# A change to a kernel

A Trainium2 kernel in Tile. Each change is traced through the code before it is run; then its result is given, and at the end why.

## The inputs

From the reference program:

~~~python
D_MODEL = 1024
BATCH = 1
SEQ = 256
DEPTH = 2
HEAD_DIM = 64
CONV_CH = 256
CONV_WIDTH = 31
NSA_HEADS = 8
NSA_KV_HEADS = 2
NSA_GROUP = NSA_HEADS // NSA_KV_HEADS
NSA_DIM = NSA_HEADS * HEAD_DIM
NSA_KV_DIM = NSA_KV_HEADS * HEAD_DIM
CMP_BLOCK = 32
CMP_STRIDE = 16
SEL_BLOCK = 64
SEL_TOP = 16
WIN = 512
FORCE_SCORE = 1e4
DIL_PAIRS = ((128, 1), (512, 4), (2048, 16))
DIL_HEADS = 4
DIL_GROUP_DIM = DIL_HEADS * HEAD_DIM
D_FF = 2816
FFN_CONV_WIDTH = 3
ROPE_THETA = 10000.0
NORM_EPS = 1e-6
Q_BLOCK = 128
ATTN_SCALE = HEAD_DIM ** -0.5
NEG_INF = -1e30
MIX_DIM = CONV_CH + NSA_DIM + DIL_GROUP_DIM
IN_WIDTHS = (CONV_CH, CONV_CH, NSA_DIM, NSA_KV_DIM, NSA_KV_DIM, NSA_KV_DIM, NSA_KV_DIM, NSA_KV_DIM, NSA_KV_DIM, 3 * NSA_HEADS, 3 * DIL_GROUP_DIM, 3 * DIL_GROUP_DIM, 3 * DIL_GROUP_DIM)
IN_DIM = 2 * CONV_CH + NSA_DIM + 6 * NSA_KV_DIM + 3 * NSA_HEADS + 9 * DIL_GROUP_DIM
kernel_name = "hymba_conv_nsa_dilated_hybrid"
~~~

The reference program's inputs, by name, type and shape:

~~~text
x: float32 [1, 256, 1024]
positions: int32 [1, 256]
attn_norm: float32 [2, 1024]
w_in: float32 [2, 1024, 4120]
conv_dw: float32 [2, 31, 256]
conv_dw_b: float32 [2, 256]
conv_ln_g: float32 [2, 256]
conv_ln_b: float32 [2, 256]
conv_pw: float32 [2, 256, 256]
conv_pw_b: float32 [2, 256]
nsa_q_norm: float32 [2, 64]
nsa_k_norm: float32 [2, 64]
cmp_k_pos: float32 [2, 32, 64]
cmp_k_w1: float32 [2, 2048, 64]
cmp_k_w2: float32 [2, 64, 64]
cmp_v_pos: float32 [2, 32, 64]
cmp_v_w1: float32 [2, 2048, 64]
cmp_v_w2: float32 [2, 64, 64]
dil_q_norm: float32 [2, 64]
dil_k_norm: float32 [2, 64]
w_out: float32 [2, 1024, 1024]
ffn_norm: float32 [2, 1024]
w_up: float32 [2, 1024, 5632]
ffn_dw: float32 [2, 3, 5632]
ffn_dw_b: float32 [2, 5632]
w_down: float32 [2, 2816, 1024]
~~~

## The kernel

This version passes the check below.

~~~python
from contextlib import ExitStack
import numpy as np
import concourse.bacc as _bacc
import concourse.bass as bass
import concourse.tile as tile
from concourse import mybir
from concourse._compat import with_exitstack
from concourse.bass_utils import run_bass_kernel_spmd
from concourse.masks import make_identity
F32 = mybir.dt.float32
F32R = mybir.dt.float32r
I32 = mybir.dt.int32
AF = mybir.ActivationFunctionType
ALU = mybir.AluOpType
AX = mybir.AxisListType
P = 128
D = 1024
KT = D // P
S = 256
NT = S // P
L = 2
FF = 2816
NF = FF // P
EPS = 1e-6
BIG = 1e30
TAPS = 31
MAGIC = float(0x5F3759DF)
ROUND = 12582912.0
TWO_PI = 6.283185307179586
PI_CLAMP = 3.1415925
IN_CHUNKS = []
IN_CHUNKS.append(("a", list(range(1280, 1792))))
IN_CHUNKS.append(("a0", list(range(1024, 1280)) + list(range(1792, 1816))))
IN_CHUNKS.append(("b", list(range(512, 1024))))
for _b in range(2):
    IN_CHUNKS.append((f"c{_b}", list(range(_b * P, _b * P + P)) + list(range(256 + _b * P, 256 + _b * P + P))))
for _j in range(2):
    for _n, _o in (("q", 1816), ("k", 2584), ("v", 3352)):
        IN_CHUNKS.append((f"d{_n}{_j}", [_o + g * 256 + _j * P + i for g in range(3) for i in range(P)]))
OUT_ORDER = (2, 3, 4, 5, 6, 0, 1, 7)
PIECE = 1024
def piece_list():
    out = []
    for l in range(L):
        for name, cols in IN_CHUNKS:
            nk = 4 if len(cols) == 256 else 2
            for h in range(KT // nk):
                out.append((l, name, h, nk * len(cols)))
            if name == "a0":
                out += [(l, "w1", 0, PIECE), (l, "w1", 1, PIECE)]
        for i in range(KT):
            out.append((l, "out", i, PIECE))
        for f in range(NF):
            out += [(l, "up", 2 * f, PIECE), (l, "up", 2 * f + 1, PIECE)]
        for i in range(NF):
            out.append((l, "down", i, PIECE))
    return out
PIECES = piece_list()
OFFSETS = np.concatenate([[0], np.cumsum([P * n for *_, n in PIECES])]).tolist()
NPF = 2 * TAPS + 8 + 32 + 512 + 128
NFF = NF * 8
def _rows(w, k0, nk):
    return w[k0 * P:(k0 + nk) * P].reshape(nk, P, -1).transpose(1, 0, 2)
def lay_stream(w_in, w1k, w1v, w_out, w_up, w_down):
    flat = np.empty((OFFSETS[-1],), np.float32)
    chunks = dict(IN_CHUNKS)
    for i, (l, name, h, n) in enumerate(PIECES):
        dst = flat[OFFSETS[i]:OFFSETS[i + 1]].reshape(P, n)
        if name == "w1":
            dst.reshape(P, 16, 64)[...] = (w1k, w1v)[h][l].reshape(16, P, 64).transpose(1, 0, 2)
        elif name == "out":
            dst[...] = _rows(w_out[l], OUT_ORDER[h], 1)[:, 0]
        elif name == "up":
            f, k = divmod(h, 2)
            v = dst.reshape(P, 4, 2, P)
            v[:, :, 0] = _rows(w_up[l][:, f * P:(f + 1) * P], 4 * k, 4)
            v[:, :, 1] = _rows(w_up[l][:, FF + f * P:FF + (f + 1) * P], 4 * k, 4)
        elif name == "down":
            dst[...] = _rows(w_down[l], h, 1)[:, 0]
        else:
            cols = chunks[name]
            nk = n // len(cols)
            dst.reshape(P, nk, len(cols))[...] = _rows(w_in[l][:, cols], h * nk, nk)
    return flat
def lay_features(i):
    out = np.zeros((L, P, NFF + NPF), np.float32)
    for l in range(L):
        c = 0
        def put(a):
            nonlocal c
            a = a.reshape(a.shape[0], -1)
            out[l, :a.shape[0], c:c + a.shape[1]] = a
            c += a.shape[1]
        taps = i["ffn_dw"][l].reshape(3, 2, NF, P)
        bias = i["ffn_dw_b"][l].reshape(1, 2, NF, P)
        put(np.concatenate([taps, bias]).transpose(3, 2, 1, 0))
        put(i["conv_dw"][l].reshape(TAPS, 2, P).transpose(2, 1, 0))
        for n in ("conv_dw_b", "conv_ln_g", "conv_ln_b", "conv_pw_b"):
            put(i[n][l].reshape(2, P).T)
        for n in ("cmp_k_pos", "cmp_v_pos"):
            put(i[n][l].reshape(16, P).T)
        put(_rows(i["conv_pw"][l], 0, 2))
        put(np.concatenate([i["cmp_k_w2"][l], i["cmp_v_w2"][l]], axis=1))
    return out
def constants():
    il = np.arange(P)[:, None]
    jl = np.arange(P)[None, :]
    causal = np.where(jl <= il, 0.0, BIG)
    zero = np.zeros((P, P))
    parts = [zero, causal, zero]
    for g, (w, r) in enumerate(((128, 1), (512, 4), (2048, 16))):
        far = P + il - jl
        parts.append(np.where((far <= w) & (far % r == 0), 0.0, BIG))
        near = il - jl
        parts.append(np.where((near >= 0) & (near % r == 0), 0.0, BIG))
    end = 16 * np.arange(16)[None, :] + 31
    seen = [end <= t * P + il for t in range(NT)]
    parts += [np.where(s, 0.0, BIG) for s in seen]
    parts += [s.astype(np.float64) for s in seen]
    head = (np.arange(P)[:, None] // 16 == np.arange(4)[None, :]).astype(np.float64)
    parts.append(head)
    half = 32
    freq = np.power(np.float32(10000.0), -np.arange(half, dtype=np.float32) / np.float32(half)).astype(np.float32)
    parts.append(np.broadcast_to(freq[None, :], (P, half)))
    return np.concatenate([np.asarray(p, np.float32) for p in parts], axis=1)
RAW_BUFS = 4
W_BUFS = 6
AHEAD = 4
CONST_N = 9 * P + 4 * 16 + 4
def inv_two_pi_parts():
    from fractions import Fraction
    digits = Fraction(15915494309189533576888376337251436203445964574046, 10 ** 50)
    out = []
    for j in range(1, 5):
        scale = Fraction(2) ** (12 * j + 2)
        q = int(digits * scale)
        p = Fraction(q, 1) / scale
        out.append(float(p))
        digits -= p
    return out
@with_exitstack
def tile_hybrid_trunk(ctx, tc, x_in, pos_in, stream, feats, gains, norms, const_in, out):
    nc = tc.nc
    cp = ctx.enter_context(tc.tile_pool(name="cp", bufs=1))
    wp = ctx.enter_context(tc.tile_pool(name="wp", bufs=3))
    sp = ctx.enter_context(tc.tile_pool(name="sp", bufs=2))
    ps = ctx.enter_context(tc.tile_pool(name="ps", bufs=1, space=bass.MemoryType.PSUM))
    def mm_bank(nm):
        return ps.tile([P, 512], F32, tag="mm", name=nm, bufs=3)
    def tp_bank(nm):
        return ps.tile([P, 512], F32, tag="tp", name=nm, bufs=2)
    def sc_bank(nm):
        return ps.tile([P, 1024], F32, tag="sc", name=nm, bufs=1)
    def o_bank(nm):
        return ps.tile([P, 512], F32, tag="o", name=nm, bufs=1)
    def copy_act(o, i, **kw):
        nc.scalar.activation(out=o, in_=i, func=AF.Copy, **kw)
    def tt(o, a, b, op):
        nc.vector.tensor_tensor(out=o, in0=a, in1=b, op=op)
    def ts(o, a, s1, s2, op0, op1=None, eng=None):
        e = eng or nc.vector
        if op1 is None:
            e.tensor_scalar(out=o, in0=a, scalar1=s1, scalar2=None, op0=op0)
        else:
            e.tensor_scalar(out=o, in0=a, scalar1=s1, scalar2=s2, op0=op0, op1=op1)
    def stt(o, a, s, b, op0, op1):
        nc.vector.scalar_tensor_tensor(out=o, in0=a, scalar=s, in1=b, op0=op0, op1=op1)
    x_sb = [cp.tile([P, D], F32, name=f"x{t}") for t in range(NT)]
    def load_x(t):
        for h in range(2):
            nc.sync.dma_start(x_sb[t][:, h * 512:(h + 1) * 512], x_in[0, t * P:(t + 1) * P, h * 512:(h + 1) * 512])
    pos_i = cp.tile([P, 3], I32, name="pos_i")
    nc.vector.memset(pos_i, 0)
    for t in range(NT):
        nc.sync.dma_start(pos_i[:, t:t + 1], pos_in[0, t * P:(t + 1) * P].rearrange("(p o) -> p o", o=1))
    for g in range(2):
        nc.sync.dma_start(
            pos_i[g * 16:g * 16 + 15, 2:3],
            pos_in[0, 31:S:16].rearrange("(c s) -> c s", s=1),
        )
    freq = cp.tile([P, 32], F32, name="freq")
    nc.sync.dma_start(freq, const_in[:, CONST_N:CONST_N + 32])
    load_x(0)
    gain_tiles = {}
    def load_gain(i):
        g = sp.tile([P, D], F32, tag="gain", name=f"gain{i}", bufs=1)
        nc.sync.dma_start(g, norms[i:i + 1, :].broadcast_to([P, D]))
        gain_tiles[i] = g
    ident = cp.tile([P, P], F32, name="ident")
    make_identity(nc, ident)
    load_gain(0)
    load_x(1)
    emitted = {}
    state = {"next": 0}
    def emit_piece():
        i = state["next"]
        l, name, h, n = PIECES[i]
        raw = wp.tile([P, PIECE], F32, tag="raw", name=f"raw{i}", bufs=RAW_BUFS)
        nc.sync.dma_start(raw[:, :n], stream[OFFSETS[i]:OFFSETS[i] + P * n].rearrange("(p n) -> p n", p=P))
        if name == "w1":
            emitted[i] = raw
        else:
            hi = wp.tile([P, PIECE], F32R, tag="whi", name=f"whi{i}", bufs=W_BUFS)
            lo = wp.tile([P, PIECE], F32R, tag="wlo", name=f"wlo{i}", bufs=W_BUFS)
            step = 512 if i < 4 else PIECE
            for a in range(0, n, step):
                b = min(n, a + step)
                copy_act(hi[:, a:b], raw[:, a:b])
                tt(lo[:, a:b], raw[:, a:b], hi[:, a:b].bitcast(F32), ALU.subtract)
            emitted[i] = (hi, lo)
        state["next"] += 1
    cursor = {"i": 0}
    def take(name):
        i = cursor["i"]
        assert PIECES[i][1] == name, (PIECES[i], name)
        while state["next"] < min(len(PIECES), i + 1 + AHEAD):
            emit_piece()
        cursor["i"] += 1
        return emitted.pop(i)
    def rsqrt_into(y, a, shape, nm):
        h = sp.tile(shape, F32, tag="nwh", name=f"nwh{nm}", bufs=2)
        t = sp.tile(shape, F32, tag="nwt", name=f"nwt{nm}", bufs=2)
        ts(y.bitcast(I32), a.bitcast(I32), -0.5, MAGIC, ALU.mult, ALU.add)
        ts(h, a, -0.5, None, ALU.mult)
        one = shape[1] == 1
        for _ in range(3):
            if one:
                ts(t, y, y, h, ALU.mult, ALU.mult)
                ts(y, t, 1.5, y, ALU.add, ALU.mult)
            else:
                tt(t, y, y, ALU.mult)
                tt(t, t, h, ALU.mult)
                stt(y, t, 1.5, y, ALU.add, ALU.mult)
    xT_hi = cp.tile([P, KT, S], F32R, name="xT_hi")
    xT_lo = cp.tile([P, KT, S], F32R, name="xT_lo")
    def norm_tile(t, gi, nm):
        x = x_sb[t]
        g = gain_tiles[gi]
        ss = sp.tile([P, 2], F32, tag="ss", name=f"ss{nm}", bufs=2)
        xn = sp.tile([P, D], F32, tag="xn", name=f"xn{nm}", bufs=1)
        for h in range(2):
            sl = slice(h * 512, h * 512 + 512)
            nc.scalar.activation(out=xn[:, sl], in_=x[:, sl], func=AF.Square, accum_out=ss[:, h:h + 1])
        a = sp.tile([P, 1], F32, tag="na", name=f"na{nm}", bufs=2)
        ts(a, ss[:, 0:1], ss[:, 1:2], 1.0 / D, ALU.add, ALU.mult)
        ts(a, a, EPS, None, ALU.add)
        r = sp.tile([P, 1], F32, tag="nr", name=f"nr{nm}", bufs=2)
        rsqrt_into(r, a, [P, 1], nm)
        for h in range(2):
            sl = slice(h * 512, h * 512 + 512)
            stt(xn[:, sl], x[:, sl], r, g[:, sl], ALU.mult, ALU.mult)
            tp = tp_bank(f"tpx{nm}{h}")
            for k in range(4):
                nc.tensor.transpose(tp[:, k * P:(k + 1) * P], xn[:, h * 512 + k * P:h * 512 + (k + 1) * P], ident)
            tv = tp.rearrange("p (k c) -> p k c", k=4)
            hi = xT_hi[:, h * 4:h * 4 + 4, t * P:(t + 1) * P]
            lo = xT_lo[:, h * 4:h * 4 + 4, t * P:(t + 1) * P]
            copy_act(hi, tv)
            tt(lo, tv, hi.bitcast(F32), ALU.subtract)
    cos_t = cp.tile([P, 3, 32], F32, name="cos_t")
    sin_t = cp.tile([P, 3, 32], F32, name="sin_t")
    with tc.tile_pool(name="trig", bufs=1) as tr:
        pos_f = tr.tile([P, 3], F32, name="pos_f")
        nc.vector.tensor_copy(pos_f, pos_i)
        ang = tr.tile([P, 3, 32], F32, name="ang")
        tt(ang, pos_f.unsqueeze(2).broadcast_to([P, 3, 32]), freq.unsqueeze(1).broadcast_to([P, 3, 32]), ALU.mult)
        sp2 = tr.tile([P, 2, 96], F32, name="sp2")
        ang2 = ang.rearrange("p a b -> p (a b)")
        ts(sp2[:, 0, :].bitcast(I32), ang2.bitcast(I32), -4096, None, ALU.bitwise_and)
        tt(sp2[:, 1, :], ang2, sp2[:, 0, :], ALU.subtract)
        parts = inv_two_pi_parts()
        xx = tr.tile([P, 2, len(parts), 96], F32, name="xx")
        rr = tr.tile([P, 2, len(parts), 96], F32, name="rr")
        for j, p in enumerate(parts):
            ts(xx[:, :, j, :], sp2, p, None, ALU.mult)
        for _ in range(2):
            ts(rr, xx, ROUND, -ROUND, ALU.add, ALU.add)
            tt(xx, xx, rr, ALU.subtract)
        tn = tr.tile([P, 96], F32, name="tn")
        rn = tr.tile([P, 96], F32, name="rn")
        nc.vector.tensor_reduce(out=tn, in_=xx.rearrange("p h j n -> p n (h j)"), op=ALU.add, axis=AX.X)
        ts(rn, tn, ROUND, -ROUND, ALU.add, ALU.add)
        tt(tn, tn, rn, ALU.subtract)
        ts(tn, tn, TWO_PI, PI_CLAMP, ALU.mult, ALU.min)
        ts(tn, tn, -PI_CLAMP, None, ALU.max)
        nc.scalar.activation(out=sin_t.rearrange("p a b -> p (a b)"), in_=tn, func=AF.Sin)
        ts(rn, tn, -1.0, None, ALU.mult)
        tt(rn, rn, tn, ALU.min)
        ts(rn, rn, TWO_PI / 4, None, ALU.add)
        nc.scalar.activation(out=cos_t.rearrange("p a b -> p (a b)"), in_=rn, func=AF.Sin)
    norm_tile(0, 0, "a00")
    emit_piece()
    norm_tile(1, 0, "a01")
    emit_piece()
    cst = cp.tile([P, CONST_N], F32, name="cst")
    nc.sync.dma_start(cst, const_in[:, 0:CONST_N])
    edge = cst[:, 0:384]
    dilm = cst[:, 384:1152]
    cmadd = cst[:, 1152:1184].rearrange("p (t c) -> p t c", t=2)
    cm01 = cst[:, 1184:1216].rearrange("p (t c) -> p t c", t=2)
    ind = cst[:, 1216:1220]
    feat = []
    grow = []
    for l in range(L):
        f = cp.tile([P, NFF], F32, name=f"ffeat{l}")
        nc.sync.dma_start(f, feats[l, :, 0:NFF])
        feat.append(f)
        g = cp.tile([P, 4, 64], F32, name=f"grow{l}")
        nc.sync.dma_start(g.rearrange("p a b -> p (a b)"), gains[l:l + 1, :].broadcast_to([P, 256]))
        grow.append(g)
    ones_m = cp.tile([P, P], F32, name="ones_m")
    nc.vector.memset(ones_m, 1.0 / 256.0)
    ones_1 = cp.tile([P, P], F32, name="ones_1")
    nc.vector.memset(ones_1, 1.0)
    a_pad = cp.tile([P, 2, S + TAPS - 1], F32, name="a_pad")
    nc.vector.memset(a_pad, 0.0)
    def dense3(o, a_hi, a_lo, b_hi, b_lo, start, stop):
        nc.tensor.matmul(o, a_hi, b_hi, start=start, stop=False)
        nc.tensor.matmul(o, a_hi, b_lo, start=False, stop=False)
        nc.tensor.matmul(o, a_lo, b_hi, start=False, stop=stop)
    def split_cols(w, nk):
        return [x[:, :].rearrange("p (k c) -> p k c", k=nk) for x in w]
    def tok_chunk(name, n, split, nm):
        banks = [mm_bank(f"{nm}_{t}") for t in range(NT)]
        def run(t, w, part):
            hi, lo = (x[:, :2 * n].rearrange("p (k c) -> p k c", k=2) for x in w)
            for k in range(2):
                kk = part * 2 + k
                dense3(banks[t][:, :n], xT_hi[:, kk, t * P:(t + 1) * P], xT_lo[:, kk, t * P:(t + 1) * P],
                       hi[:, k, :], lo[:, k, :], kk == 0, kk == KT - 1)
        if split:
            w = [take(name) for _ in range(4)]
            for t in range(NT):
                for part in range(4):
                    run(t, w[part], part)
        else:
            for part in range(4):
                w = take(name)
                for t in range(NT):
                    run(t, w, part)
        return banks
    def feat_block(ws, bank):
        parts = [split_cols(w, 4) for w in ws]
        for h in range(2):
            for k in range(KT):
                hi, lo = parts[k // 4]
                sl = slice(h * P, (h + 1) * P)
                dense3(bank[:, h * S:(h + 1) * S], hi[:, k % 4, sl], lo[:, k % 4, sl], xT_hi[:, k, :], xT_lo[:, k, :], k == 0, k == KT - 1)
    for l in range(L):
        f = sp.tile([P, NPF], F32, tag="feat", name=f"feat{l}", bufs=1)
        nc.gpsimd.dma_start(f, feats[l, :, NFF:])
        ffp = feat[l].rearrange("p (f h k) -> p f h k", f=NF, h=2)
        c0 = 0
        def field(n):
            nonlocal c0
            v = f[:, c0:c0 + n]
            c0 += n
            return v
        dw = field(2 * TAPS).rearrange("p (b k) -> p b k", b=2)
        dwb, lng, lnb, pwb = (field(2) for _ in range(4))
        pe = field(32).rearrange("p (a i) -> p a i", a=2)
        pw = field(512).rearrange("p (k m) -> p k m", k=2)
        w2 = field(128)[0:64].rearrange("p (a e) -> p a e", a=2)
        mctx = ExitStack()
        mp = mctx.enter_context(tc.tile_pool(name=f"mix{l}", bufs=1))
        gs = mp.tile([P, 4, 64], F32, name="gs")
        gc = mp.tile([P, 4, 64], F32, name="gc")
        for q in range(4):
            s = -0.125 if q in (0, 2) else 1.0
            ts(gc[:, q, :], grow[l][:, q, :], s, 1.0, ALU.mult, ALU.mult, eng=nc.gpsimd)
            ts(gs[:, q, 0:32], grow[l][:, q, 32:64], -s, 1.0, ALU.mult, ALU.mult, eng=nc.gpsimd)
            ts(gs[:, q, 32:64], grow[l][:, q, 0:32], s, 1.0, ALU.mult, ALU.mult, eng=nc.gpsimd)
        ctab = []
        stab = []
        for q in range(4):
            ns = 3 if q == 1 else 2
            c = mp.tile([P, ns, 2, 32], F32, name=f"ctab{q}")
            s = mp.tile([P, ns, 2, 32], F32, name=f"stab{q}")
            for dst, tr_, gg in ((c, cos_t, gc), (s, sin_t, gs)):
                nc.gpsimd.tensor_tensor(
                    out=dst,
                    in0=tr_[:, 0:ns, :].unsqueeze(2).broadcast_to([P, ns, 2, 32]),
                    in1=gg[:, q, :].rearrange("p (a b) -> p a b", a=2).unsqueeze(1).broadcast_to([P, ns, 2, 32]),
                    op=ALU.mult,
                )
            ctab.append(c)
            stab.append(s)
        def rope(srcs, H, q, slots, nm, dup=False, np_=P):
            n = len(srcs)
            def small(tag):
                return mp.tile([P, n * H], F32, tag=tag, name=f"{tag}{nm}", bufs=2)[:np_]
            a, r, h_, t_ = (small(x) for x in ("ra", "rr", "rh", "rt"))
            z1s = []
            for i in range(n):
                v = srcs[i].rearrange("p (h d) -> p h d", h=H)
                z1 = mp.tile([P, H * 64], F32, tag="zr", name=f"z1{nm}{i}", bufs=3)[:np_].rearrange("p (h d) -> p h d", h=H)
                z2 = mp.tile([P, H, 64], F32, tag="z2", name=f"z2{nm}{i}", bufs=1)[:np_]
                sq = mp.tile([P, 64], F32, tag="sq", name=f"sq{nm}{i}", bufs=2)[:np_]
                for h in range(H):
                    nc.scalar.activation(out=sq, in_=v[:, h], func=AF.Square, accum_out=a[:, i * H + h:i * H + h + 1])
                cb = ctab[q][:np_, slots[i]].rearrange("p a b -> p (a b)").unsqueeze(1).broadcast_to([np_, H, 64])
                tt(z1, v, cb, ALU.mult)
                sb = stab[q][:np_, slots[i]].unsqueeze(1).broadcast_to([np_, H, 2, 32])
                tt(z2.rearrange("p h (a b) -> p h a b", a=2), v.rearrange("p h (a b) -> p h a b", a=2)[:, :, ::-1, :], sb, ALU.mult)
                tt(z1, z1, z2, ALU.add)
                z1s.append(z1)
            ts(a, a, 1.0 / 64.0, EPS, ALU.mult, ALU.add)
            ts(r.bitcast(I32), a.bitcast(I32), -0.5, MAGIC, ALU.mult, ALU.add)
            ts(h_, a, -0.5, None, ALU.mult)
            for _ in range(3):
                tt(t_, r, r, ALU.mult)
                tt(t_, t_, h_, ALU.mult)
                stt(r, t_, 1.5, r, ALU.add, ALU.mult)
            outs = []
            for i in range(n):
                rv = r[:, i * H:(i + 1) * H].unsqueeze(2)
                if dup:
                    d = mp.tile([P, H * 2 * 64], F32, tag="zr", name=f"zd{nm}{i}", bufs=3)[:np_]
                    tt(d.rearrange("p (h u d) -> p h u d", h=H, u=2), z1s[i].unsqueeze(2).broadcast_to([np_, H, 2, 64]),
                       rv.unsqueeze(3).broadcast_to([np_, H, 2, 64]), ALU.mult)
                    outs.append(d)
                else:
                    tt(z1s[i], z1s[i], rv.broadcast_to([np_, H, 64]), ALU.mult)
                    outs.append(z1s[i].rearrange("p h d -> p (h d)"))
            return outs
        load_gain(2 * l + 1)
        yT_hi = mp.tile([P, KT, S], F32R, name="yT_hi")
        yT_lo = mp.tile([P, KT, S], F32R, name="yT_lo")
        KG = [mp.tile([P, 528], F32, name=f"KG{g}") for g in range(2)]
        vN = mp.tile([P, NT, 2, P], F32, name="vN")
        banks = tok_chunk("a", 512, True, f"A{l}")
        kss = []
        for t in range(NT):
            bk = banks[t].rearrange("p (a e) -> p a e", a=2)
            ks = mp.tile([P, 256], F32, tag="ksw", name=f"ksw{t}", bufs=2)
            copy_act(ks.rearrange("p (a e) -> p a e", a=2), bk[:, :, 0:P])
            copy_act(vN[:, t], bk[:, :, P:2 * P])
            kss.append(ks)
        krs = rope(kss, 4, 1, (0, 1), "k", dup=True)
        for t in range(NT):
            kr = krs[t]
            tp = tp_bank(f"tpk{t}")
            for i in range(4):
                nc.tensor.transpose(tp[:, i * P:(i + 1) * P], kr[:, i * P:(i + 1) * P], ident)
            for g in range(2):
                copy_act(KG[g][:, P - t * P:2 * P - t * P], tp[:, g * P:(g + 1) * P])
                copy_act(KG[g][:, 272 + t * P:272 + t * P + P], tp[:, (2 + g) * P:(3 + g) * P])
        sg = mp.tile([P, NT, 24], F32, name="sg")
        flat = [mp.tile([P, 16, 2, 16], F32, tag="dq" if a == 0 else "dk", name=f"flat{a}") for a in range(2)]
        banks = tok_chunk("a0", 280, False, f"A0{l}")
        kvc = mp.tile([P, NT, 2, 2, 2, 64], F32, tag="acc", name="kvc")
        for t in range(NT):
            b = banks[t]
            for u in range(2):
                copy_act(kvc[:, t, :, :, u, :], b[:, 0:256].rearrange("p (a h d) -> p a h d", a=2, h=2))
            nc.scalar.activation(out=sg[:, t, :], in_=b[:, 256:280], func=AF.Tanh, scale=0.5)
        ts(sg, sg, 0.5, 0.5, ALU.mult, ALU.add)
        w1 = [take("w1").rearrange("p (i e) -> p i e", i=16) for _ in range(2)]
        for a in range(2):
            nc.gpsimd.tensor_copy(flat[a][:, :, :, 15], pe[:, a].unsqueeze(2).broadcast_to([P, 16, 2]))
            tp = tp_bank(f"tpc{a}")
            for h in range(2):
                for t in range(NT):
                    nc.tensor.transpose(tp[:, h * S + t * P:h * S + (t + 1) * P],
                                        kvc[:, t, a, h].rearrange("p u d -> p (u d)"), ident)
            for h in range(2):
                for u in range(2):
                    pr = slice(u * 64, u * 64 + 64)
                    src = tp[pr, h * S:(h + 1) * S].rearrange("p (c i u) -> p u i c", i=8, u=2)
                    for m in range(2):
                        copy_act(flat[a][pr, m * 8:m * 8 + 8, h, 0:15], src[:, u, :, m:m + 15])
        hp = tp_bank("hid")
        for a in range(2):
            for i in range(16):
                nc.tensor.matmul(hp[0:64, a * 32:a * 32 + 32], w1[a][:, i, :], flat[a][:, i].rearrange("p h c -> p (h c)"),
                                 start=(i == 0), stop=(i == 15))
        hz = mp.tile([64, 64], F32, name="hz")
        hb = mp.tile([64, 2, 1], F32, name="hb")
        copy_act(hb, hp[0:64, 0:64].rearrange("p (a c) -> p a c", a=2)[:, :, 15:16])
        for a in range(2):
            nc.scalar.activation(out=hz[:, a * 32:a * 32 + 32], in_=hp[0:64, a * 32:a * 32 + 32], func=AF.Identity, bias=hb[:, a, :])
        ht = mp.tile([64, 64], F32, name="ht")
        nc.scalar.activation(out=ht, in_=hz, func=AF.Tanh, scale=0.5)
        ts(ht, ht, 0.5, 0.5, ALU.mult, ALU.add)
        hk = mp.tile([64, 32], F32, name="hk")
        tt(hk, hz[:, 0:32], ht[:, 0:32], ALU.mult)
        hv = mp.tile([64, 2, 4, 16], F32, name="hv")
        for g in range(2):
            s = slice(32 + g * 16, 48 + g * 16)
            tt(hv[:, g], hz[:, s].unsqueeze(1).broadcast_to([64, 4, 16]), ht[:, s].unsqueeze(1).broadcast_to([64, 4, 16]), ALU.mult)
        cp2 = tp_bank("cmp2")
        nc.tensor.matmul(cp2[0:32, 0:64], hk, w2[:, 0, :], start=True, stop=True)
        for g in range(2):
            nc.tensor.matmul(cp2[0:64, 64 + g * 64:128 + g * 64], hv[:, g].rearrange("p r c -> p (r c)"), w2[:, 1, :], start=True, stop=True)
        kcd = rope([cp2[0:32, 0:64]], 1, 1, (2,), "c", dup=True, np_=32)[0]
        vbig = mp.tile([64, 2, 4, 64], F32, name="vbig")
        for g in range(2):
            tt(vbig[:, g], cp2[0:64, 64 + g * 64:128 + g * 64].unsqueeze(1).broadcast_to([64, 4, 64]),
               ind[0:64].unsqueeze(2).broadcast_to([64, 4, 64]), ALU.mult)
        tpq = tp_bank("tpkc")
        nc.tensor.transpose(tpq[:, 0:32], kcd, ident[0:32, 0:32])
        for g in range(2):
            copy_act(KG[g][:, 256:272], tpq[:, g * 16:g * 16 + 16])
        QT = mp.tile([P, 4, S], F32, tag="QT", name="QT", bufs=1)
        banks = tok_chunk("b", 512, False, f"B{l}")
        qrs = rope(banks, 8, 0, (0, 1), "q")
        for t in range(NT):
            tp = tp_bank(f"tpq{t}")
            for i in range(4):
                nc.tensor.transpose(tp[:, i * P:(i + 1) * P], qrs[t][:, i * P:(i + 1) * P], ident)
            copy_act(QT[:, :, t * P:(t + 1) * P], tp.rearrange("p (k c) -> p k c", k=4))
        for b in range(2):
            ws = [take(f"c{b}") for _ in range(2)]
            bank = mm_bank(f"cv{l}{b}")
            feat_block(ws, bank)
            th = mp.tile([P, S], F32, tag="cth", name=f"cth{b}", bufs=1)
            nc.scalar.activation(out=th, in_=bank[:, S:2 * S], func=AF.Tanh, scale=0.5)
            stt(a_pad[:, b, TAPS - 1:], th, 1.0, bank[:, 0:S], ALU.add, ALU.mult)
        dwh = mp.tile([P, 2, TAPS], F32, name="dwh")
        ts(dwh, dw, 0.5, None, ALU.mult)
        ab = mp.tile([P, 2, 2, S], F32, tag="acc", name="acc")
        acc = ab[:, 0]
        sq = ab[:, 1]
        for b in range(2):
            nc.scalar.activation(out=acc[:, b], in_=a_pad[:, b, 0:S], func=AF.Identity, scale=dwh[:, b, 0:1], bias=dwb[:, b:b + 1])
        taps = [(b, k) for k in range(1, TAPS) for b in range(2)]
        def conv_taps(n):
            for _ in range(min(n, len(taps))):
                b, k = taps.pop(0)
                stt(acc[:, b], a_pad[:, b, k:k + S], dwh[:, b, k:k + 1], acc[:, b], ALU.mult, ALU.add)
        def nsa_group(g):
            cs = mp.tile([P, NT, 4, 16], F32, tag="cs", name=f"cs{g}", bufs=2)
            pTs = []
            for pr in range(2):
                pair = 2 * g + pr
                negm = mp.tile([P, 2, 2, 2], F32, tag="negm", name=f"negm{pair}", bufs=2)
                dd = mp.tile([P, 2, 2, 2], F32, tag="dd", name=f"dd{pair}", bufs=2)
                ms0 = mp.tile([P, 2, 2, P], F32, tag="ms", name=f"ms0{pair}", bufs=4)
                msl = [mp.tile([P, 2, 2, P], F32, tag="ms", name=f"ms1{pair}{j}", bufs=4) for j in range(2)]
                sc = sc_bank(f"sc0{pair}")
                for j in range(2):
                    hp_ = slice(j * 64, j * 64 + 64)
                    nc.tensor.matmul(sc[:, j * 512:j * 512 + 272], QT[hp_, pair, 0:P], KG[g][hp_, P:P + 272], start=True, stop=True)
                for j in range(2):
                    for w in range(2):
                        o = j * 512 + w * 144
                        nc.vector.tensor_tensor_reduce(out=ms0[:, j, w, :], in0=sc[:, o:o + P], in1=edge[:, P:2 * P], op0=ALU.add, op1=ALU.min,
                                                       scale=1.0, scalar=3.0e38, accum_out=negm[:, 0, j, w:w + 1])
                tt(cs[:, 0, 2 * pr:2 * pr + 2, :], sc.rearrange("p (j c) -> p j c", j=2)[:, :, P:P + 16],
                   cmadd[:, 0, :].unsqueeze(1).broadcast_to([P, 2, 16]), ALU.add)
                for j in range(2):
                    hp_ = slice(j * 64, j * 64 + 64)
                    sc = sc_bank(f"sc1{pair}{j}")
                    nc.tensor.matmul(sc[:, 0:256], QT[hp_, pair, P:2 * P], KG[g][hp_, 0:256], start=True, stop=True)
                    nc.tensor.matmul(sc[:, 512:784], QT[hp_, pair, P:2 * P], KG[g][hp_, 256:528], start=True, stop=True)
                    for w in range(2):
                        o = w * 528
                        nc.vector.tensor_tensor_reduce(out=msl[j][:, w].rearrange("p a b -> p (a b)"), in0=sc[:, o:o + 256],
                                                       in1=edge[:, P - w * P:3 * P - w * P], op0=ALU.add, op1=ALU.min,
                                                       scale=1.0, scalar=3.0e38, accum_out=negm[:, 1, j, w:w + 1])
                    tt(cs[:, 1, 2 * pr + j, :], sc[:, 512:528], cmadd[:, 1, :], ALU.add)
                for j in range(2):
                    for w in range(2):
                        m = ms0[:, j, w, :]
                        nc.scalar.activation(out=m, in_=m, func=AF.Exp, scale=-1.0, bias=negm[:, 0, j, w:w + 1], accum_out=dd[:, 0, j, w:w + 1])
                for j in range(2):
                    for w in range(2):
                        m = msl[j][:, w]
                        nc.scalar.activation(out=m, in_=m, func=AF.Exp, scale=-1.0, bias=negm[:, 1, j, w:w + 1], accum_out=dd[:, 1, j, w:w + 1])
                ddf = dd.rearrange("p q j w -> p (q j w)")
                nc.vector.reciprocal(out=ddf, in_=ddf)
                gv = sg.rearrange("p t (h s) -> p t h s", s=3)[:, :, 2 * pair:2 * pair + 2, 1:3]
                tt(dd, dd, gv, ALU.mult)
                pT2 = []
                for j in range(2):
                    pT = mp.tile([P, 3, 3, P], F32, tag="pT", name=f"pT{pair}{j}", bufs=4)[:, 0:2]
                    for w in range(2):
                        copy_act(ms0[:, j, w, :], ms0[:, j, w, :], scale=dd[:, 0, j, w:w + 1])
                    tp = tp_bank(f"tp0{pair}{j}")
                    for w in range(2):
                        nc.tensor.transpose(tp[:, w * P:(w + 1) * P], ms0[:, j, w, :], ident)
                    copy_act(pT[:, :, 0, :], tp[:, 0:256].rearrange("p (a c) -> p a c", a=2))
                    for w in range(2):
                        copy_act(msl[j][:, w], msl[j][:, w], scale=dd[:, 1, j, w:w + 1])
                    tp = tp_bank(f"tp1{pair}{j}")
                    for i, (w, e) in enumerate(((0, 1), (0, 0), (1, 0), (1, 1))):
                        nc.tensor.transpose(tp[:, i * P:(i + 1) * P], msl[j][:, w, e, :], ident)
                    copy_act(pT[:, :, 1:3, :], tp.rearrange("p (a k c) -> p a k c", a=2, k=2))
                    pT2.append(pT)
                pTs.append(pT2)
            mn = mp.tile([P, 8], F32, tag="mn", name=f"mn{g}", bufs=2)
            csf = cs.rearrange("p t h c -> p (t h) c")
            nc.vector.tensor_reduce(out=mn, in_=csf, op=ALU.min, axis=AX.X)
            tt(csf, csf, mn.unsqueeze(2).broadcast_to([P, 8, 16]), ALU.subtract)
            nc.scalar.activation(out=csf, in_=csf, func=AF.Exp, scale=-1.0)
            tt(cs, cs, cm01.unsqueeze(2).broadcast_to([P, NT, 4, 16]), ALU.mult)
            nc.vector.tensor_reduce(out=mn, in_=csf, op=ALU.add, axis=AX.X)
            ts(mn, mn, 1e-30, None, ALU.max)
            nc.vector.reciprocal(out=mn, in_=mn)
            gv = sg.rearrange("p t (h s) -> p t h s", s=3)[:, :, 4 * g:4 * g + 4, 0]
            tt(mn.rearrange("p (t h) -> p t h", t=NT), mn.rearrange("p (t h) -> p t h", t=NT), gv, ALU.mult)
            tt(csf, csf, mn.unsqueeze(2).broadcast_to([P, 8, 16]), ALU.mult)
            tp = tp_bank(f"tpcm{g}")
            for t in range(NT):
                nc.tensor.transpose(tp[0:64, t * P:(t + 1) * P], cs[:, t].rearrange("p h c -> p (h c)"), ident)
            pc = mp.tile([64, S], F32, tag="pc", name=f"pc{g}", bufs=1)
            copy_act(pc, tp[0:64, 0:S])
            for pr in range(2):
                pair = 2 * g + pr
                ob = o_bank(f"o{pair}")
                for j in range(2):
                    pT = pTs[pr][j]
                    os_ = ob[j * 64:j * 64 + 64, 0:S]
                    for w in range(2):
                        vv = [vN[:, t, w, g * 64:g * 64 + 64] for t in range(NT)]
                        nc.tensor.matmul(os_, vv[0], pT[:, w, 0:2, :].rearrange("p a c -> p (a c)"), start=(w == 0), stop=False, skip_group_check=True)
                        nc.tensor.matmul(os_[:, P:S], vv[1], pT[:, w, 2, :], start=False, stop=False, skip_group_check=True)
                nc.tensor.matmul(ob[:, 0:S], vbig[:, g, 2 * pr:2 * pr + 2].rearrange("p a d -> p (a d)"), pc, start=False, stop=True, skip_group_check=True)
                copy_act(yT_hi[:, 2 + pair, :], ob[:, 0:S])
                tt(yT_lo[:, 2 + pair, :], ob[:, 0:S], yT_hi[:, 2 + pair, :].bitcast(F32), ALU.subtract)
        for g in range(2):
            nsa_group(g)
        def conv_tail():
            tp = tp_bank("lnm")
            for b in range(2):
                nc.tensor.matmul(tp[:, 0:S], ones_m, acc[:, b], start=(b == 0), stop=(b == 1))
            for b in range(2):
                tt(acc[:, b], acc[:, b], tp[:, 0:S], ALU.subtract)
                nc.scalar.activation(out=sq[:, b], in_=acc[:, b], func=AF.Square)
            vp = tp_bank("lnv")
            for t in range(NT):
                for b in range(2):
                    nc.tensor.matmul(vp[:, t:t + 1], sq[:, b, t * P:(t + 1) * P], ones_m[:, 0:1], start=(b == 0), stop=(b == 1))
            va = mp.tile([P, 2], F32, name="va")
            ts(va, vp[:, 0:2], EPS, None, ALU.add)
            rs = mp.tile([P, 2], F32, name="rs")
            rsqrt_into(rs, va, [P, 2], f"ln{l}")
            dg = mp.tile([P, 2, P], F32, name="dg")
            bp = tp_bank("lnb")
            for t in range(NT):
                ts(dg[:, t], ident, rs[:, t:t + 1], None, ALU.mult)
                nc.tensor.matmul(bp[:, t * P:(t + 1) * P], ones_1, dg[:, t], start=True, stop=True)
            for b in range(2):
                tt(acc[:, b], acc[:, b], bp[:, 0:S], ALU.mult)
                ts(acc[:, b], acc[:, b], lng[:, b:b + 1], lnb[:, b:b + 1], ALU.mult, ALU.add)
                nc.scalar.activation(out=sq[:, b], in_=acc[:, b], func=AF.Tanh, scale=0.5)
                stt(acc[:, b], sq[:, b], 1.0, acc[:, b], ALU.add, ALU.mult)
            pp = tp_bank("pwp")
            for m in range(2):
                for k in range(2):
                    nc.tensor.matmul(pp[:, m * S:(m + 1) * S], pw[:, k, m * P:(m + 1) * P], acc[:, k], start=(k == 0), stop=(k == 1))
            for m in range(2):
                ts(sq[:, m], pp[:, m * S:(m + 1) * S], 0.5, pwb[:, m:m + 1], ALU.mult, ALU.add)
                copy_act(yT_hi[:, m, :], sq[:, m])
                tt(yT_lo[:, m, :], sq[:, m], yT_hi[:, m, :].bitcast(F32), ALU.subtract)
        def dil_load(jp):
            dq = mp.tile([P, 3, S], F32, tag="dq", name=f"dq{jp}", bufs=1)
            dk = mp.tile([P, 3, S], F32, tag="dk", name=f"dk{jp}", bufs=1)
            dv = mp.tile([P, NT, 384], F32, tag="dv", name=f"dv{jp}", bufs=1)
            for nm, dst, q in (("q", dq, 2), ("k", dk, 3)):
                banks = tok_chunk(f"d{nm}{jp}", 384, False, f"D{nm}{jp}{l}")
                conv_taps(15)
                zrs = rope([b[:, 0:384] for b in banks], 6, q, (0, 1), f"d{nm}{jp}")
                for t in range(NT):
                    tp = tp_bank(f"tpd{nm}{jp}{t}")
                    for i in range(3):
                        nc.tensor.transpose(tp[:, i * P:(i + 1) * P], zrs[t][:, i * P:(i + 1) * P], ident)
                    copy_act(dst[:, :, t * P:(t + 1) * P], tp[:, 0:384].rearrange("p (k c) -> p k c", k=3))
            banks = tok_chunk(f"dv{jp}", 384, False, f"Dv{jp}{l}")
            for t in range(NT):
                copy_act(dv[:, t, :], banks[t][:, 0:384])
            return dq, dk, dv
        def dil_attn(jp, dq, dk, dv):
            negm = mp.tile([P, 2, 2], F32, tag="dnegm", name=f"dnegm{jp}", bufs=2)
            dd = mp.tile([P, 2, 2], F32, tag="ddd", name=f"ddd{jp}", bufs=2)
            dm = dilm.rearrange("p (g c) -> p g c", g=3)
            pTs = []
            m0s = []
            sc = sc_bank(f"dsc0{jp}")
            for j in range(2):
                hp_ = slice(j * 64, j * 64 + 64)
                for g in range(3):
                    nc.tensor.matmul(sc[:, j * 512 + g * P:j * 512 + (g + 1) * P], dq[hp_, g, 0:P], dk[hp_, g, 0:P], start=True, stop=True)
            for j in range(2):
                m0 = mp.tile([P, 3, P], F32, tag="ms", name=f"dm0{jp}{j}", bufs=4)
                nc.vector.tensor_tensor_reduce(out=m0, in0=sc[:, j * 512:j * 512 + 384].rearrange("p (g c) -> p g c", g=3), in1=dm[:, :, P:2 * P],
                                               op0=ALU.add, op1=ALU.min, scale=1.0, scalar=3.0e38, accum_out=negm[:, 0, j:j + 1])
                m0s.append(m0)
            for j in range(2):
                hp_ = slice(j * 64, j * 64 + 64)
                sc = sc_bank(f"dsc1{jp}{j}")
                for g in range(3):
                    nc.tensor.matmul(sc[:, g * 256:(g + 1) * 256], dq[hp_, g, P:S], dk[hp_, g, :], start=True, stop=True)
                m1 = mp.tile([P, 768], F32, tag="ms", name=f"dm1{jp}{j}", bufs=4)
                nc.vector.tensor_tensor_reduce(out=m1, in0=sc[:, 0:768], in1=dilm, op0=ALU.add, op1=ALU.min, scale=1.0, scalar=3.0e38,
                                               accum_out=negm[:, 1, j:j + 1])
                m0 = m0s[j].rearrange("p g c -> p (g c)")
                for q, m in ((0, m0), (1, m1)):
                    nc.scalar.activation(out=m, in_=m, func=AF.Exp, scale=-1.0, bias=negm[:, q, j:j + 1], accum_out=dd[:, q, j:j + 1])
                nc.vector.reciprocal(out=dd[:, :, j], in_=dd[:, :, j])
                pT = mp.tile([P, 3, 3, P], F32, tag="pT", name=f"dpT{jp}{j}", bufs=4)
                ts(m0, m0, dd[:, 0, j:j + 1], None, ALU.mult)
                tp = tp_bank(f"dtp0{jp}{j}")
                for g in range(3):
                    nc.tensor.transpose(tp[:, g * P:(g + 1) * P], m0[:, g * P:(g + 1) * P], ident)
                copy_act(pT[:, :, 0, :], tp[:, 0:384].rearrange("p (g c) -> p g c", g=3))
                ts(m1, m1, dd[:, 1, j:j + 1], None, ALU.mult)
                for g0, g1 in ((0, 2), (2, 3)):
                    tp = tp_bank(f"dtp1{jp}{j}{g0}")
                    n = 2 * (g1 - g0)
                    for i in range(n):
                        nc.tensor.transpose(tp[:, i * P:(i + 1) * P], m1[:, g0 * 256 + i * P:g0 * 256 + (i + 1) * P], ident)
                    copy_act(pT[:, g0:g1, 1:3, :], tp[:, 0:n * P].rearrange("p (g k c) -> p g k c", g=g1 - g0, k=2))
                pTs.append(pT)
            ob = o_bank(f"do{jp}")
            for j in range(2):
                os_ = ob[j * 64:j * 64 + 64, 0:S]
                for g in range(3):
                    c = (2 * g + j) * 64
                    nc.tensor.matmul(os_, dv[:, 0, c:c + 64], pTs[j][:, g, 0:2, :].rearrange("p a c -> p (a c)"), start=(g == 0), stop=False,
                                     skip_group_check=True)
                    nc.tensor.matmul(os_[:, P:S], dv[:, 1, c:c + 64], pTs[j][:, g, 2, :], start=False, stop=(g == 2), skip_group_check=True)
            copy_act(yT_hi[:, 6 + jp, :], ob[:, 0:S])
            tt(yT_lo[:, 6 + jp, :], ob[:, 0:S], yT_hi[:, 6 + jp, :].bitcast(F32), ALU.subtract)
        d0 = dil_load(0)
        dil_attn(0, *d0)
        d1 = dil_load(1)
        conv_taps(100)
        conv_tail()
        dil_attn(1, *d1)
        def proj(name, npieces, kts, a_hi, a_lo, acc, tail):
            def run(t, w, i, nhs=(0, 1)):
                hi, lo = w
                kk = kts[i]
                for nh in nhs:
                    sl = slice(nh * 512, nh * 512 + 512)
                    dense3(acc[t][nh], a_hi[:, kk, t * P:(t + 1) * P], a_lo[:, kk, t * P:(t + 1) * P], hi[:, sl], lo[:, sl],
                           i == 0, i == npieces - 1)
            for i in range(npieces - tail):
                w = take(name)
                for t in range(NT):
                    run(t, w, i)
            ws = [take(name) for _ in range(tail)]
            for t in range(NT):
                for nh in range(2):
                    for i in range(tail):
                        run(t, ws[i], npieces - tail + i, (nh,))
        mmb = [mm_bank(f"oa{l}{i}") for i in range(2)]
        scb = sc_bank(f"ob{l}")
        proj("out", KT, OUT_ORDER, yT_hi, yT_lo, [mmb, [scb[:, 0:512], scb[:, 512:1024]]], 4)
        for t in range(NT):
            src = mmb if t == 0 else [scb[:, 0:512], scb[:, 512:1024]]
            for nh in range(2):
                sl = slice(nh * 512, nh * 512 + 512)
                tt(x_sb[t][:, sl], x_sb[t][:, sl], src[nh], ALU.add)
            norm_tile(t, 2 * l + 1, f"f{l}{t}")
        mctx.close()
        if l + 1 < L:
            load_gain(2 * l + 2)
        fctx = ExitStack()
        fp = fctx.enter_context(tc.tile_pool(name=f"ffn{l}", bufs=1))
        gT_hi = fp.tile([P, NF, S], F32R, name="gT_hi")
        gT_lo = fp.tile([P, NF, S], F32R, name="gT_lo")
        def up_head(n):
            ws = [[split_cols(take("up"), 4) for _ in range(2)] for _ in range(n)]
            uts = []
            for t in range(NT):
                tb = mm_bank(f"ut{l}{t}")
                for i in range(n):
                    for k in range(KT):
                        hi, lo = ws[i][k // 4]
                        dense3(tb[:, i * 256:(i + 1) * 256], xT_hi[:, k, t * P:(t + 1) * P], xT_lo[:, k, t * P:(t + 1) * P],
                               hi[:, k % 4, :], lo[:, k % 4, :], k == 0, k == KT - 1)
                ut = fp.tile([P, 512], F32, tag="ut", name=f"uts{l}{t}", bufs=2)
                copy_act(ut, tb)
                uts.append(ut)
            out = []
            for i in range(n):
                bank = mm_bank(f"up{l}{i}")
                for h in range(2):
                    for t in range(NT):
                        nc.tensor.transpose(bank[:, h * S + t * P:h * S + (t + 1) * P], uts[t][:, i * 256 + h * P:i * 256 + (h + 1) * P], ident)
                out.append(bank)
            return out
        def up_block(fb):
            ws = [take("up") for _ in range(2)]
            bank = mm_bank(f"up{l}{fb}")
            feat_block(ws, bank)
            return bank
        NH = 2
        heads = up_head(NH)
        for fb in range(NF):
            bank = heads[fb] if fb < NH else up_block(fb)
            u = fp.tile([P, 2, S], F32, tag="u", name=f"u{l}{fb}", bufs=3)
            for h in range(2):
                z = bank[:, h * S:(h + 1) * S]
                c = ffp[:, fb, h]
                nc.scalar.activation(out=u[:, h], in_=z, func=AF.Identity, scale=c[:, 2:3], bias=c[:, 3:4])
                stt(u[:, h, 1:], z[:, 0:S - 1], c[:, 1:2], u[:, h, 1:], ALU.mult, ALU.add)
                stt(u[:, h, 2:], z[:, 0:S - 2], c[:, 0:1], u[:, h, 2:], ALU.mult, ALU.add)
            sl_ = fp.tile([P, S], F32, tag="sl", name=f"sl{l}{fb}", bufs=2)
            nc.scalar.activation(out=sl_, in_=u[:, 0], func=AF.Silu)
            tt(sl_, sl_, u[:, 1], ALU.mult)
            copy_act(gT_hi[:, fb, :], sl_)
            tt(gT_lo[:, fb, :], sl_, gT_hi[:, fb, :].bitcast(F32), ALU.subtract)
        dnb = [tp_bank(f"da{l}{i}") for i in range(2)]
        scb = sc_bank(f"db{l}")
        proj("down", NF, list(range(NF)), gT_hi, gT_lo, [dnb, [scb[:, 0:512], scb[:, 512:1024]]], 4)
        for t in range(NT):
            src = dnb if t == 0 else [scb[:, 0:512], scb[:, 512:1024]]
            for nh in range(2):
                sl = slice(nh * 512, nh * 512 + 512)
                tt(x_sb[t][:, sl], x_sb[t][:, sl], src[nh], ALU.add)
                if l == L - 1:
                    nc.sync.dma_start(out[0, t * P:(t + 1) * P, sl], x_sb[t][:, sl])
            if l + 1 < L:
                norm_tile(t, 2 * l + 2, f"a{l + 1}{t}")
        fctx.close()
def kernel(**inputs):
    i = {k: np.asarray(v) for k, v in inputs.items()}
    arrays = {
        "in_x": np.ascontiguousarray(i["x"]),
        "in_positions": np.ascontiguousarray(i["positions"]),
        "in_stream": lay_stream(i["w_in"], i["cmp_k_w1"], i["cmp_v_w1"], i["w_out"], i["w_up"], i["w_down"]),
        "in_feats": lay_features(i),
        "in_gains": np.ascontiguousarray(
            np.concatenate([i["nsa_q_norm"], i["nsa_k_norm"], i["dil_q_norm"], i["dil_k_norm"]], axis=1)),
        "in_norms": np.ascontiguousarray(np.stack([i["attn_norm"], i["ffn_norm"]], axis=1).reshape(2 * L, D)),
        "in_const": constants(),
    }
    nc = _bacc.Bacc("TRN2", target_bir_lowering=False, num_devices=1)
    args = [nc.dram_tensor(n, a.shape, mybir.dt.from_np(a.dtype), kind="ExternalInput").ap() for n, a in arrays.items()]
    o = nc.dram_tensor("out_0", tuple(i["x"].shape), F32, kind="ExternalOutput").ap()
    with tile.TileContext(nc) as tc:
        tile_hybrid_trunk(tc, *args, o)
    r = run_bass_kernel_spmd(nc, [arrays], core_ids=[0])
    return r.results[0]["out_0"]
~~~

## The check

Each version is built for the chip and then run in the instruction-level simulator with its race detector on. The run must end, and the outputs must be finite and agree with the reference within bounds. A version can fail by a data race, a semaphore race, a deadlock, NaN or inf, wrong values, a read of memory that it has not written, or a refusal by the build. The simulator fills memory that was never written with NaN and refuses most reads of bytes that still belong to an earlier tile. Tile gives a tile its slot at its first write; tiles of one tag take their slots in the order in which the code first writes them, while other ready work may be reordered; a deadlock over slots is found when the kernel is built.

## Change 1, to the kernel above

~~~diff
--- before.py
+++ after.py
@@ -257,6 +257,7 @@
             lo = xT_lo[:, h * 4:h * 4 + 4, t * P:(t + 1) * P]
             copy_act(hi, tv)
             tt(lo, tv, hi.bitcast(F32), ALU.subtract)
+    norm_tile(0, 0, "a00")
     cos_t = cp.tile([P, 3, 32], F32, name="cos_t")
     sin_t = cp.tile([P, 3, 32], F32, name="sin_t")
     with tc.tile_pool(name="trig", bufs=1) as tr:
@@ -288,7 +289,6 @@
         tt(rn, rn, tn, ALU.min)
         ts(rn, rn, TWO_PI / 4, None, ALU.add)
         nc.scalar.activation(out=cos_t.rearrange("p a b -> p (a b)"), in_=rn, func=AF.Sin)
-    norm_tile(0, 0, "a00")
     emit_piece()
     norm_tile(1, 0, "a01")
     emit_piece()
@@ -528,11 +528,12 @@
             for _ in range(min(n, len(taps))):
                 b, k = taps.pop(0)
                 stt(acc[:, b], a_pad[:, b, k:k + S], dwh[:, b, k:k + 1], acc[:, b], ALU.mult, ALU.add)
-        def nsa_group(g):
-            cs = mp.tile([P, NT, 4, 16], F32, tag="cs", name=f"cs{g}", bufs=2)
-            pTs = []
-            for pr in range(2):
-                pair = 2 * g + pr
+        nsa_state = {}
+        def nsa_pair(pair):
+                g, pr = divmod(pair, 2)
+                if pr == 0:
+                    nsa_state[g] = (mp.tile([P, NT, 4, 16], F32, tag="cs", name=f"cs{g}", bufs=2), [])
+                cs, pTs = nsa_state[g]
                 negm = mp.tile([P, 2, 2, 2], F32, tag="negm", name=f"negm{pair}", bufs=2)
                 dd = mp.tile([P, 2, 2, 2], F32, tag="dd", name=f"dd{pair}", bufs=2)
                 ms0 = mp.tile([P, 2, 2, P], F32, tag="ms", name=f"ms0{pair}", bufs=4)
@@ -588,6 +589,8 @@
                     copy_act(pT[:, :, 1:3, :], tp.rearrange("p (a k c) -> p a k c", a=2, k=2))
                     pT2.append(pT)
                 pTs.append(pT2)
+        def nsa_finish(g):
+            cs, pTs = nsa_state.pop(g)
             mn = mp.tile([P, 8], F32, tag="mn", name=f"mn{g}", bufs=2)
             csf = cs.rearrange("p t h c -> p (t h) c")
             nc.vector.tensor_reduce(out=mn, in_=csf, op=ALU.min, axis=AX.X)
@@ -618,8 +621,6 @@
                 nc.tensor.matmul(ob[:, 0:S], vbig[:, g, 2 * pr:2 * pr + 2].rearrange("p a d -> p (a d)"), pc, start=False, stop=True, skip_group_check=True)
                 copy_act(yT_hi[:, 2 + pair, :], ob[:, 0:S])
                 tt(yT_lo[:, 2 + pair, :], ob[:, 0:S], yT_hi[:, 2 + pair, :].bitcast(F32), ALU.subtract)
-        for g in range(2):
-            nsa_group(g)
         def conv_tail():
             tp = tp_bank("lnm")
             for b in range(2):
@@ -653,24 +654,26 @@
                 ts(sq[:, m], pp[:, m * S:(m + 1) * S], 0.5, pwb[:, m:m + 1], ALU.mult, ALU.add)
                 copy_act(yT_hi[:, m, :], sq[:, m])
                 tt(yT_lo[:, m, :], sq[:, m], yT_hi[:, m, :].bitcast(F32), ALU.subtract)
-        def dil_load(jp):
-            dq = mp.tile([P, 3, S], F32, tag="dq", name=f"dq{jp}", bufs=1)
-            dk = mp.tile([P, 3, S], F32, tag="dk", name=f"dk{jp}", bufs=1)
+        dil_state = {}
+        def dil_qk(nm, jp):
+            q = 2 if nm == "q" else 3
+            dst = mp.tile([P, 3, S], F32, tag=f"d{nm}", name=f"d{nm}{jp}", bufs=1)
+            dil_state[nm] = dst
+            banks = tok_chunk(f"d{nm}{jp}", 384, False, f"D{nm}{jp}{l}")
+            zrs = rope([b[:, 0:384] for b in banks], 6, q, (0, 1), f"d{nm}{jp}")
+            for t in range(NT):
+                tp = tp_bank(f"tpd{nm}{jp}{t}")
+                for i in range(3):
+                    nc.tensor.transpose(tp[:, i * P:(i + 1) * P], zrs[t][:, i * P:(i + 1) * P], ident)
+                copy_act(dst[:, :, t * P:(t + 1) * P], tp[:, 0:384].rearrange("p (k c) -> p k c", k=3))
+        def dil_v(jp):
             dv = mp.tile([P, NT, 384], F32, tag="dv", name=f"dv{jp}", bufs=1)
-            for nm, dst, q in (("q", dq, 2), ("k", dk, 3)):
-                banks = tok_chunk(f"d{nm}{jp}", 384, False, f"D{nm}{jp}{l}")
-                conv_taps(15)
-                zrs = rope([b[:, 0:384] for b in banks], 6, q, (0, 1), f"d{nm}{jp}")
-                for t in range(NT):
-                    tp = tp_bank(f"tpd{nm}{jp}{t}")
-                    for i in range(3):
-                        nc.tensor.transpose(tp[:, i * P:(i + 1) * P], zrs[t][:, i * P:(i + 1) * P], ident)
-                    copy_act(dst[:, :, t * P:(t + 1) * P], tp[:, 0:384].rearrange("p (k c) -> p k c", k=3))
+            dil_state["v"] = dv
             banks = tok_chunk(f"dv{jp}", 384, False, f"Dv{jp}{l}")
             for t in range(NT):
                 copy_act(dv[:, t, :], banks[t][:, 0:384])
-            return dq, dk, dv
-        def dil_attn(jp, dq, dk, dv):
+        def dil_attn(jp):
+            dq, dk, dv = (dil_state[x] for x in "qkv")
             negm = mp.tile([P, 2, 2], F32, tag="dnegm", name=f"dnegm{jp}", bufs=2)
             dd = mp.tile([P, 2, 2], F32, tag="ddd", name=f"ddd{jp}", bufs=2)
             dm = dilm.rearrange("p (g c) -> p g c", g=3)
@@ -722,12 +725,27 @@
                     nc.tensor.matmul(os_[:, P:S], dv[:, 1, c:c + 64], pTs[j][:, g, 2, :], start=False, stop=(g == 2), skip_group_check=True)
             copy_act(yT_hi[:, 6 + jp, :], ob[:, 0:S])
             tt(yT_lo[:, 6 + jp, :], ob[:, 0:S], yT_hi[:, 6 + jp, :].bitcast(F32), ALU.subtract)
-        d0 = dil_load(0)
-        dil_attn(0, *d0)
-        d1 = dil_load(1)
+        nsa_pair(0)
+        dil_qk("q", 0)
+        conv_taps(6)
+        nsa_pair(1)
+        dil_qk("k", 0)
+        conv_taps(6)
+        nsa_finish(0)
+        nsa_pair(2)
+        dil_v(0)
+        conv_taps(6)
+        nsa_pair(3)
+        nsa_finish(1)
+        dil_attn(0)
+        dil_qk("q", 1)
+        conv_taps(10)
+        dil_qk("k", 1)
+        conv_taps(12)
+        dil_v(1)
         conv_taps(100)
         conv_tail()
-        dil_attn(1, *d1)
+        dil_attn(1)
         def proj(name, npieces, kts, a_hi, a_lo, acc, tail):
             def run(t, w, i, nhs=(0, 1)):
                 hi, lo = w
~~~

### Trace

1. The diff, in order.
 - `norm_tile(0, 0, "a00")` moves above the `cos_t`/`sin_t` tiles and the `trig` pool. It touches `x_sb[0]`, `gain_tiles[0]`, the sp tags `ss`, `xn`, `na`, `nr`, `nwh`, `nwt`, PSUM tag `tp`, and `xT_hi`/`xT_lo` columns 0:128.
 - `nsa_group(g)` splits into `nsa_pair(pair)` and `nsa_finish(g)`, with `cs` and `pTs` carried in `nsa_state`. Tags `cs`, `negm`, `dd`, `ms`, `pT`, `sc`, `tp`, then `mn`, `pc`, `o`.
 - The loop that called `nsa_group` is removed.
 - `dil_load` splits into `dil_qk(nm, jp)` and `dil_v(jp)`, with results in `dil_state`. Tags `dq`, `dk`, `dv`, `mm`, `zr`, `z2`, `tp`. The inner `conv_taps(15)` goes.
 - `dil_attn` takes its tiles from `dil_state`.
 - A new call order interleaves the NSA pairs, the dilated loads and `conv_taps`.

2. Is everything that the moved norm reads already written? `load_x(0)` issues both halves of `x_sb[0]`, `make_identity(nc, ident)` and `load_gain(0)` follow, and `xT_hi`/`xT_lo` are created just above `def norm_tile`. `ss[:, 0:1]` and `ss[:, 1:2]` are both written by `accum_out` before `ts(a, ...)`. Nothing in `norm_tile` names `cos_t`, `freq` or `pos_i`. The trig block reads `pos_i` and `freq`, which the norm does not write. The a00 and a01 tiles of tag `xn` (one slot) are still written in the order a00, a01, and a00's transposes do not depend on a01. The activation functions (Square, Copy, Sin) are unchanged; the Trainium skill's ScalarE page says the compiler back end puts a table load before each activation that needs one, so the swap of order costs at most a load. Closed.

3. Do Python scope and indentation hold? The `nsa_pair` body stands at 16 columns throughout, the depth of the former inner loop. It begins with `g, pr = divmod(pair, 2)`: pair 0 gives (0,0), 1 gives (0,1), 2 gives (1,0), 3 gives (1,1). At pr 0 the state is created; at pr 1 it is looked up. `nsa_finish` has its body at 12 columns and keeps its own `for pr in range(2)` with `pair = 2 * g + pr`. `nsa_state.pop(0)` comes after pairs 0 and 1, `pop(1)` after pairs 2 and 3. Every name used later (`pTs`, `cs`, `g`) is bound.

4. Is `cs` complete before its reduction? Pair 0 writes `cs[:, 0, 0:2]` and `cs[:, 1, 0]`, `cs[:, 1, 1]`; pair 1 writes `cs[:, 0, 2:4]` and `cs[:, 1, 2]`, `cs[:, 1, 3]`. That is all of [2, 4, 16]. `nsa_finish(0)` comes after both. Pairs 2 and 3 do the same for `cs1`, and the tag has two slots. No unwritten element is read.

5. Could tag `pT` (4 slots) close a cycle? First writes in code order: pair 0 takes slots 1 and 2, pair 1 slots 3 and 4. Then `nsa_finish(0)` reads all four as matmul operands. Pair 2 wants slots 1 and 2, pair 3 slots 3 and 4, `nsa_finish(1)` reads them, and `dil_attn(0)` takes two more. A fifth tile before `nsa_finish(0)` could have deadlocked, if those readers then had to wait for work behind it. The intervening `dil_qk("q", 0)` and `dil_qk("k", 0)` contain no `pT`, so the fifth tile is pair 2's, after the readers.

6. Tag `ms` (4 slots): each pair writes ms0, msl0, msl1, three tiles, whose last readers are transposes in the same pair. Pair 1's ms0 uses slot 4 and its msl0 waits for one of pair 0's three tiles to be transposed; that work depends only on pair 0's own values, `sg` and `tp` banks. `negm` and `dd` have two slots and no reader outside the pair. Closed for a middle trip and for the last.

7. Do tags `dq`, `dk`, `dv` (one slot each) meet a live holder? The first holders of `dq` and `dk` are `flat[0]` and `flat[1]`, last read by the 16-step matmuls into `hp`, which precede both `QT` and all pairs. `dil_qk("q", 0)` then writes dq0, and its readers are the score matmuls in `dil_attn(0)`. `dil_qk("q", 1)` is called after `dil_attn(0)`, as are `dil_qk("k", 1)` and `dil_v(1)`. None of those three is needed by `dil_attn(0)`. The waits run one way.

8. Does `dil_state` deliver the right tiles? At `dil_attn(0)` it holds q0, k0, v0; `"qkv"` unpacks to dq, dk, dv in that order. At `dil_attn(1)` all three have been replaced by the second set. `q = 2 if nm == "q" else 3` matches the former `("q", dq, 2), ("k", dk, 3)`.

9. Does the weight cursor agree? `IN_CHUNKS` orders dq0, dk0, dv0, dq1, dk1, dv1, each with 384 columns, nk 2 and four pieces. The calls are exactly q0, k0, v0, q1, k1, v1. The assertion in `take` holds each time. At each `take`, `state["next"]` reaches i + 5, so at most five of the six `whi`/`wlo` slots are spoken for in a non-split chunk, while pairs use neither tag.

10. PSUM: tags mm 3 banks, tp 2, sc 1024 fp32 = 2 banks, o 1, total 8, unchanged. A `dil_qk` takes two mm banks, released after rope; the pairs use sc and tp only. Can an interleaved group's start clear another's bits? The PSUM page clears over one bank and the written quadrants. Here projection groups sit in mm banks and scores in sc banks, and `ob` is opened and closed within one `nsa_finish`. Within `ob`, j = 0 and j = 1 start on partitions 0–63 and 64–127, different quadrants, and `vbig` accumulates after both. Closed.

11. Rope's shared tags: `zr` has three slots. A `dil_qk` uses two, both last read by its transposes before the next rope's third and fourth writes are needed. `z2` (one slot) and the small tags (two) die inside the call. No pair uses them.

12. Convolution count: `taps` has 30 × 2 = 60 entries. Calls take 6 + 6 + 6 + 10 + 12 = 40, and `conv_taps(100)` takes the last 20 before `conv_tail`. The first is (0,1), a middle one (index 30) is (0,16), the last (1,30), each a read-modify-write of `acc[:, b]` in traced order. `acc` is seeded with tap 0 before the first pair. The `acc` tag's earlier holder `kvc` was last read in the compression transposes. `sq` is first written in `conv_tail`.

13. Is every `yT` column written before `proj("out", ...)`? Columns 2 to 5 come from the two finishes, 6 and 7 from `dil_attn`, 0 and 1 from `conv_tail`. All precede it. No tile shape, tag or buffer count grows, so no space sum is needed.

14. Weighing: the riskiest new access is pair 2's first write of tag `pT` while earlier probabilities could be live; `nsa_finish(0)` placed before `nsa_pair(2)` closes it. Next is dq1 over dq0, closed by `dil_attn(0)` standing first. The arithmetic per tile is unchanged and only the order of independent work moves. No fault was found, so the forecast is a pass.

Verdict before the run: it passes the check (chance of passing: 95 in 100).

### Result

The version passed the check.

## Why change 1 passed

A near version deadlocked:

~~~text
DeadlockException: Deadlock detected!
Tile feat1_4484 (needed by I-4485, InstDMACopy from kernel.py::351) is waiting for a slot of tag 'feat' of pool 'sp' (bufs=1); all of that tag's slots are held by feat0_225.
Tile gain2_2385 (needed by I-2386, InstDMACopy from kernel.py::187) is waiting for a slot of tag 'gain' of pool 'sp' (bufs=1); all of that tag's slots are held by gain1_260.
Tile dpT00_1558 (needed by I-1564, InstActivation from kernel.py::157) is waiting for a slot of tag 'pT' of pool 'mix0' (bufs=4); all of that tag's slots are held by pT20_1358, pT21_1373, pT30_1506, pT31_1521.
[cut]
~~~

From that version to this one:

~~~diff
--- before.py
+++ after.py
@@ -737,8 +737,8 @@
         conv_taps(6)
         nsa_pair(3)
+        nsa_finish(1)
         dil_attn(0)
         dil_qk("q", 1)
         conv_taps(10)
-        nsa_finish(1)
         dil_qk("k", 1)
         conv_taps(12)
~~~

The new order could most easily break on tag `pT` of pool `mix{l}`, which has `bufs=4`. Each NSA pair first-writes two `pT` tiles, and their only matmul readers stand in `nsa_finish`. Pairs 2 and 3 therefore fill all four slots, and `dil_attn(0)` first-writes two more. The line that keeps this right is `nsa_finish(1)`, placed between `nsa_pair(3)` and `dil_attn(0)`.

The near version has that call after `conv_taps(10)`. Its message says `dpT00_1558` waits while pT20, pT21, pT30 and pT31 hold every slot. Their readers then stand behind `dil_attn(0)`.

Those readers likely cannot be moved ahead. `o2` shares the one-slot tag `o` with `do0`, and `do0` needs the `dpT` tiles. The `tpcm1` bank also comes after the `dtp` banks of `dil_attn(0)` in tag `tp`. The printed part of the message names neither link. The waits on `gain2` and `feat1` are likely downstream, since `gain1` and `feat0` still have blocked readers.

The rule that tiles of one tag get slots in code order of first write is the stated rule of the check. The message supplies the held slots. `nsa_finish(0)` before `nsa_pair(2)` likewise keeps the readers ahead of the first writes of pair 2's tiles. Its removal was not run.

On a chip. No chip run of this version is shown, and a pass in the simulator leaves that open.

The trace in hindsight. Step 5 decided it: it counts four `pT` slots, two per pair, and lists `nsa_finish(1)` as reading them before `dil_attn(0)` takes two more. Step 14 ranks pair 2's first write as the riskiest. The near run shows the same hazard one stage later, at `dpT00`, which step 5 covers by its order but does not work through. Recounts agree: 60 taps, of which 40 are spent before the last call takes 20; 3 + 2 + 2 + 1 = 8 PSUM banks; three `ms` tiles per pair. The pass settles the doubts on `dq`, `dk`, `dv`, `zr` and the weight cursor for the build and simulator.

To carry over. When a routine is split into a producer part and a consumer part and other work is interleaved, count the live tiles of every shared tag at each call. Check that the consumer of the oldest tiles is traced before the first write that needs their slots, or at least does not have to wait for that write or for work behind it.
